# Causal masking of the prompt attention moved from the score matmuls to the exponentiated weights, and the turn of the row maxima rewritten

A Trainium2 kernel in raw Bass, reviewed for correctness before it was run.

## The reference

~~~python
import jax, jax.numpy as jnp
from jax import lax
import numpy as np
D_MODEL = 1024
BATCH = 1
SEQ = 2048
DEPTH = 2
DEC_BATCH = 8
DEC_SEQ = 1
PAST_LEN = 4096
PAGE_SIZE = 128
A_WIDTH = D_MODEL // 2
A_GROUPS = 4
A_GROUP_DIM = A_WIDTH // A_GROUPS
CHUNK = 128
B_WIDTH = D_MODEL // 2
B_BLOCKS = 8
B_BLOCK_DIM = B_WIDTH // B_BLOCKS
CONV_W = 4
LRU_C = 8.0
C_HEADS = 16
C_HEAD_DIM = D_MODEL // C_HEADS
C_WIDTH = C_HEADS * C_HEAD_DIM
Q_BLOCK = 128
ATTN_SCALE = C_HEAD_DIM ** -0.5
IN0 = 3 * A_WIDTH + 2 * B_WIDTH
IN1 = 4 * C_WIDTH + C_HEADS
EPS = 1e-6
kernel_name = "hybrid_gmlp_rglru_fox_step"
def _rmsnorm(x, g):
    xf = x.astype(jnp.float32)
    y = xf * lax.rsqrt(jnp.mean(xf * xf, axis=-1, keepdims=True) + EPS)
    return (y * g.astype(jnp.float32)).astype(x.dtype)
def _gmlp_mix(u, v, v_g, w_s, b_s):
    Bn, L, _ = v.shape
    u = jax.nn.gelu(u).reshape(Bn, L, A_GROUPS, A_GROUP_DIM)
    v = _rmsnorm(jax.nn.gelu(v).reshape(Bn, L, A_GROUPS, A_GROUP_DIM), v_g)
    pad = (-L) % CHUNK
    vp = jnp.pad(v, ((0, 0), (0, pad), (0, 0), (0, 0)))
    nc = (L + pad) // CHUNK
    vc = vp.reshape(Bn, nc, CHUNK, A_GROUPS, A_GROUP_DIM)
    causal = jnp.tril(jnp.ones((CHUNK, CHUNK), dtype=bool))
    w = jnp.where(causal[None], w_s, jnp.zeros_like(w_s))
    s = jnp.einsum('gts,bcsgd->bctgd', w, vc) + jnp.transpose(b_s)[:, :, None]
    s = s.reshape(Bn, nc * CHUNK, A_GROUPS, A_GROUP_DIM)[:, :L]
    return (u * s).reshape(Bn, L, A_WIDTH), v.reshape(Bn, L, A_WIDTH)
def _lin_combine(c1, c2):
    a1, b1 = c1
    a2, b2 = c2
    return a1 * a2, a2 * b1 + b2
def _rglru_mix(xb, conv_buf, h0, conv_w, conv_b, w_r, b_r, w_i, b_i, lam):
    Bn, L, _ = xb.shape
    xpad = jnp.concatenate([conv_buf.astype(xb.dtype), xb], axis=1)
    xc = conv_b
    for tap in range(CONV_W):
        xc = xc + conv_w[tap] * xpad[:, tap:tap + L]
    new_buf = xpad[:, L:]
    xr = xc.reshape(Bn, L, B_BLOCKS, B_BLOCK_DIM)
    r = jax.nn.sigmoid(jnp.einsum('blhi,hij->blhj', xr, w_r) + b_r).reshape(Bn, L, B_WIDTH)
    gi = jax.nn.sigmoid(jnp.einsum('blhi,hij->blhj', xr, w_i) + b_i).reshape(Bn, L, B_WIDTH)
    log_a = -LRU_C * r.astype(jnp.float32) * jax.nn.softplus(-lam.astype(jnp.float32))
    a = jnp.exp(log_a)
    bterm = jnp.sqrt(-jnp.expm1(2.0 * log_a)) * (gi * xc).astype(jnp.float32)
    bterm = bterm.at[:, 0].add(a[:, 0] * h0.astype(jnp.float32))
    _, h = lax.associative_scan(_lin_combine, (a, bterm), axis=1)
    return h.astype(xb.dtype), new_buf, h[:, -1].astype(h0.dtype)
def _layer_ab(x, conv_buf, h0, norm_g, w_in, v_g, w_s, b_s, conv_w, conv_b,
              w_r, b_r, w_i, b_i, lam, w_out):
    xn = _rmsnorm(x, norm_g)
    proj = xn @ w_in
    u, v, ga, xb, gb = jnp.split(
        proj, [A_WIDTH, 2 * A_WIDTH, 3 * A_WIDTH, 3 * A_WIDTH + B_WIDTH], axis=-1)
    a_out, v_rows = _gmlp_mix(u, v, v_g, w_s, b_s)
    b_out, new_buf, h_last = _rglru_mix(xb, conv_buf, h0, conv_w, conv_b, w_r, b_r, w_i, b_i, lam)
    mixed = jnp.concatenate([a_out * jax.nn.silu(ga), b_out * jax.nn.silu(gb)], axis=-1)
    return x + mixed @ w_out, v_rows, new_buf, h_last
def _fox_project(x, norm_g, w_in, b_f, q_g, k_g):
    Bn, L, _ = x.shape
    proj = _rmsnorm(x, norm_g) @ w_in
    q, k, v, g, f = jnp.split(proj, [C_WIDTH, 2 * C_WIDTH, 3 * C_WIDTH, 4 * C_WIDTH], axis=-1)
    q = _rmsnorm(q.reshape(Bn, L, C_HEADS, C_HEAD_DIM), q_g)
    k = _rmsnorm(k.reshape(Bn, L, C_HEADS, C_HEAD_DIM), k_g)
    v = v.reshape(Bn, L, C_HEADS, C_HEAD_DIM)
    logf = jax.nn.log_sigmoid((f + b_f).astype(jnp.float32))
    return q, k, v, g, logf
def _fox_prompt_attention(q, k, v, logf):
    Bn, L, H, hd = q.shape
    nb = L // Q_BLOCK
    ck = jnp.transpose(jnp.cumsum(logf, axis=1), (0, 2, 1))
    qb = q.reshape(Bn, nb, Q_BLOCK, H, hd).transpose(1, 0, 2, 3, 4)
    cqb = ck.reshape(Bn, H, nb, Q_BLOCK).transpose(2, 0, 1, 3)
    key_pos = jnp.arange(L)
    def one_block(args):
        q_i, cq_i, blk = args
        s = jnp.einsum('bqhd,bkhd->bhqk', q_i, k).astype(jnp.float32) * ATTN_SCALE
        s = s + cq_i[..., :, None] - ck[:, :, None, :]
        q_pos = blk * Q_BLOCK + jnp.arange(Q_BLOCK)
        mask = key_pos[None, :] <= q_pos[:, None]
        p = jax.nn.softmax(jnp.where(mask, s, -jnp.inf), axis=-1)
        return jnp.einsum('bhqk,bkhd->bqhd', p.astype(v.dtype), v)
    out = lax.map(one_block, (qb, cqb, jnp.arange(nb)))
    return out.transpose(1, 0, 2, 3, 4).reshape(Bn, L, H * hd)
def _fox_sample_attention(q, k, v, logf, past_k, past_v, past_logf):
    Bn, T, H, hd = q.shape
    P = past_k.shape[1]
    k_all = jnp.concatenate([past_k.astype(k.dtype), k], axis=1)
    v_all = jnp.concatenate([past_v.astype(v.dtype), v], axis=1)
    csum = jnp.cumsum(jnp.concatenate([past_logf.astype(jnp.float32), logf], axis=1), axis=1)
    ck = jnp.transpose(csum, (0, 2, 1))
    cq = ck[:, :, P:]
    s = jnp.einsum('bqhd,bkhd->bhqk', q, k_all).astype(jnp.float32) * ATTN_SCALE
    s = s + cq[..., :, None] - ck[:, :, None, :]
    mask = jnp.arange(P + T)[None, :] <= (P + jnp.arange(T))[:, None]
    p = jax.nn.softmax(jnp.where(mask, s, -jnp.inf), axis=-1)
    out = jnp.einsum('bhqk,bkhd->bqhd', p.astype(v_all.dtype), v_all)
    return out.reshape(Bn, T, H * hd)
def setup_inputs(seed: int = 0) -> dict:
    key = jax.random.key(seed)
    ks = jax.random.split(key, 32)
    n_pages = PAST_LEN // PAGE_SIZE
    used = DEC_BATCH * n_pages
    n_pool = used + max(1, used // 4)
    nrm = lambda k, shape, scale: jax.random.normal(k, shape, jnp.float32) * scale
    page_table = jax.random.permutation(ks[0], n_pool)[:used].reshape(DEC_BATCH, n_pages).astype(jnp.int32)
    a0 = jax.random.uniform(ks[1], (B_WIDTH,), jnp.float32, 0.9, 0.999)
    return {
        "x_prompt": nrm(ks[2], (BATCH, SEQ, D_MODEL), 1.0),
        "x_sample": nrm(ks[3], (DEC_BATCH, DEC_SEQ, D_MODEL), 1.0),
        "state_lru_conv": nrm(ks[4], (DEC_BATCH, CONV_W - 1, B_WIDTH), 1.0),
        "state_lru_h": nrm(ks[5], (DEC_BATCH, B_WIDTH), 0.5),
        "cache_k": nrm(ks[6], (n_pool, PAGE_SIZE, C_HEADS, C_HEAD_DIM), 1.0),
        "cache_v": nrm(ks[7], (n_pool, PAGE_SIZE, C_HEADS, C_HEAD_DIM), 1.0),
        "cache_logf": jax.nn.log_sigmoid(3.0 + nrm(ks[8], (n_pool, PAGE_SIZE, C_HEADS), 1.0)),
        "page_table": page_table,
        "norm0_g": 1.0 + nrm(ks[9], (D_MODEL,), 0.02),
        "w_in0": nrm(ks[10], (D_MODEL, IN0), D_MODEL ** -0.5),
        "gmlp_v_g": 1.0 + nrm(ks[11], (A_GROUPS, A_GROUP_DIM), 0.02),
        "gmlp_w_s": nrm(ks[12], (A_GROUPS, CHUNK, CHUNK), CHUNK ** -0.5),
        "gmlp_b_s": 1.0 + nrm(ks[13], (A_GROUPS, CHUNK), 0.02),
        "lru_conv_w": nrm(ks[14], (CONV_W, B_WIDTH), CONV_W ** -0.5),
        "lru_conv_b": nrm(ks[15], (B_WIDTH,), 0.02),
        "lru_w_r": nrm(ks[16], (B_BLOCKS, B_BLOCK_DIM, B_BLOCK_DIM), B_BLOCK_DIM ** -0.5),
        "lru_b_r": nrm(ks[17], (B_BLOCKS, B_BLOCK_DIM), 0.02),
        "lru_w_i": nrm(ks[18], (B_BLOCKS, B_BLOCK_DIM, B_BLOCK_DIM), B_BLOCK_DIM ** -0.5),
        "lru_b_i": nrm(ks[19], (B_BLOCKS, B_BLOCK_DIM), 0.02),
        "lru_lambda": jnp.log(a0) - jnp.log1p(-a0),
        "w_out0": nrm(ks[20], (A_WIDTH + B_WIDTH, D_MODEL), (A_WIDTH + B_WIDTH) ** -0.5),
        "norm1_g": 1.0 + nrm(ks[21], (D_MODEL,), 0.02),
        "w_in1": nrm(ks[22], (D_MODEL, IN1), D_MODEL ** -0.5),
        "fox_b_f": 3.0 + nrm(ks[23], (C_HEADS,), 0.1),
        "q_norm_g": 1.0 + nrm(ks[24], (C_HEAD_DIM,), 0.02),
        "k_norm_g": 1.0 + nrm(ks[25], (C_HEAD_DIM,), 0.02),
        "w_out1": nrm(ks[26], (C_WIDTH, D_MODEL), C_WIDTH ** -0.5),
    }
def reference(x_prompt, x_sample, state_lru_conv, state_lru_h, cache_k, cache_v, cache_logf,
              page_table, norm0_g, w_in0, gmlp_v_g, gmlp_w_s, gmlp_b_s, lru_conv_w, lru_conv_b,
              lru_w_r, lru_b_r, lru_w_i, lru_b_i, lru_lambda, w_out0, norm1_g, w_in1, fox_b_f,
              q_norm_g, k_norm_g, w_out1):
    yp, ys = x_prompt, x_sample
    Bp = x_prompt.shape[0]
    Bs = x_sample.shape[0]
    for layer in range(DEPTH):
        if layer % 2 == 0:
            ab_params = (norm0_g, w_in0, gmlp_v_g, gmlp_w_s, gmlp_b_s, lru_conv_w, lru_conv_b,
                         lru_w_r, lru_b_r, lru_w_i, lru_b_i, lru_lambda, w_out0)
            conv0 = jnp.zeros((Bp, CONV_W - 1, B_WIDTH), yp.dtype)
            h0 = jnp.zeros((Bp, B_WIDTH), yp.dtype)
            yp, _, lru_conv_p, lru_h_p = _layer_ab(yp, conv0, h0, *ab_params)
            ys, gmlp_v_s, lru_conv_s, lru_h_s = _layer_ab(ys, state_lru_conv, state_lru_h, *ab_params)
        else:
            q, k_p, v_p, g, logf_p = _fox_project(yp, norm1_g, w_in1, fox_b_f, q_norm_g, k_norm_g)
            att = _fox_prompt_attention(q, k_p, v_p, logf_p)
            yp = yp + (att * jax.nn.silu(g)) @ w_out1
            q, k_s, v_s, g, logf_s = _fox_project(ys, norm1_g, w_in1, fox_b_f, q_norm_g, k_norm_g)
            past_k = cache_k[page_table].reshape(Bs, -1, C_HEADS, C_HEAD_DIM)
            past_v = cache_v[page_table].reshape(Bs, -1, C_HEADS, C_HEAD_DIM)
            past_logf = cache_logf[page_table].reshape(Bs, -1, C_HEADS)
            att = _fox_sample_attention(q, k_s, v_s, logf_s, past_k, past_v, past_logf)
            ys = ys + (att * jax.nn.silu(g)) @ w_out1
    return (yp, ys, lru_conv_p, lru_h_p, k_p, v_p, logf_p,
            gmlp_v_s, lru_conv_s, lru_h_s, k_s, v_s, logf_s)
_drawn_inputs = setup_inputs
def setup_inputs(seed=0):
    import zlib
    import numpy as np
    out = dict(_drawn_inputs(seed))
    spreads = {}
    factors = {'gmlp_v_g': 2.724,
     'gmlp_b_s': 8.0,
     'lru_b_r': 8.0,
     'lru_b_i': 6.424,
     'norm1_g': 2.727,
     'q_norm_g': 8.0,
     'k_norm_g': 2.872}
    for name, (base, spread) in spreads.items():
        noise = np.random.default_rng([zlib.crc32(name.encode()), seed]).standard_normal(out[name].shape)
        drawn = base * np.exp(spread * noise) if base else spread * noise
        out[name] = __import__('jax').numpy.asarray(drawn.astype(out[name].dtype))
    for name, factor in factors.items():
        out[name] = (out[name] * factor).astype(out[name].dtype)
    return out
~~~

## The kernel before

This version passed the check below.

Parts that the change does not touch are left out, as marked.

~~~python
import concourse.bass as bass
from concourse import mybir
from contextlib import ExitStack
F32 = mybir.dt.float32
F32R = mybir.dt.float32r
U32 = mybir.dt.uint32
I32 = mybir.dt.int32
ACT = mybir.ActivationFunctionType
ALU = mybir.AluOpType
AX = mybir.AxisListType
ds = bass.ds
P = 128
EPS = 1e-6
LRU_C = 8.0
NEG = -1.0e30
class Shapes:
    def __init__(s, a):
        _, s.T, s.D = a["x_prompt"].shape
        s.B = a["x_sample"].shape[0]
        s.KB = s.D // P
        s.AW = s.D // 2
        s.G = s.AW // P
# ... lines 23 to 37 left out
class Stage:
# ... lines 39 to 45 left out
    def sb(s, n, shape, dt=F32):
        return s.ctx.enter_context(s.nc.sbuf_tensor(f"{s.name}_{n}", shape, dt))
    def ps(s, n, shape):
        return s.ctx.enter_context(s.nc.psum_tensor(f"{s.name}_{n}", shape, F32))
    def sem(s, n):
        s.used.append(s.nc.alloc_semaphore(name=f"{s.name}_{n}"))
# ... lines 52 to 67 left out
def setup(nc, z, a, C):
    with ExitStack() as ctx:
        S = Stage(nc, ctx, "su")
# ... lines 71 to 100 left out
        def _(pool):
# ... lines 102 to 112 left out
            nc.gpsimd.affine_select(out=C.wst[:], in_=C.wst[:], compare_op=ALU.is_ge, fill=0.0, base=0,
                                    pattern=[[0, z.G], [1, P]], channel_multiplier=-1).then_inc(wmask, 1)
            pool.wait_ge(wmask, 1)
        @block.tensor
# ... lines 117 to 155 left out
def tiles_stage(nc, z, C, name, x_of, norm_g=None, xh=None, xl=None, mix=None, w_out=None, x_out=None, lsum=None):
    with ExitStack() as ctx:
        S = Stage(nc, ctx, name)
# ... lines 159 to 192 left out
        def _(sp):
# ... lines 194 to 199 left out
            def load(n, s, rows, col, first):
# ... lines 201 to 205 left out
                if proj:
                    if first is None:
                        sp.wait_ge(mxd if lsum is not None else prd, n - 1)
                    sp.dma_start(mt[:, s, :, 0:rows],
                                 mix[:, ds(col, rows)].rearrange("(k p) t -> p k t", p=P)).then_inc(m_in[s], 16)
# ... lines 211 to 251 left out
        def _(pool):
# ... lines 253 to 256 left out
            if lsum is not None:
                nc.gpsimd.memset(expand[:], 1.0).then_inc(exd, 1)
                pool.wait_ge(exd, 1)
                nc.gpsimd.affine_select(out=expand[:], in_=expand[:], compare_op=ALU.is_ge, fill=0.0, base=0,
                                        pattern=[[1, z.D]], channel_multiplier=-z.HD).then_inc(exd, 1)
                pool.wait_ge(exd, 2)
                nc.gpsimd.affine_select(out=expand[:], in_=expand[:], compare_op=ALU.is_ge, fill=0.0, base=z.HD - 1,
                                        pattern=[[-1, z.D]], channel_multiplier=z.HD).then_inc(exd, 1)
        @block.vector
        def _(dve):
# ... lines 267 to 366 left out
def layer0(nc, z, a, C, xh, xl, mixed, out):
    TILES = 5
    cols = [z.AW, 0, 2 * z.AW, 3 * z.AW, 4 * z.AW]
    wslot = [j % 2 for j in range(TILES)]
    T, TS, TP, CW, NCH = z.T, z.TS, z.TP, z.CW, z.NCH
    WW = TP + z.TAPS - 1
    with ExitStack() as ctx:
        S = Stage(nc, ctx, "l0")
# ... lines 375 to 377 left out
        W = [S.sb(f"w{x}", [P, WW if x == 3 else TP]) for x in range(5)]
# ... lines 379 to 391 left out
        QT = z.NQ + 1
# ... lines 393 to 408 left out
        def _(pool):
            nc.gpsimd.memset(wr[:], 0.0).then_inc(wz, 1)
            nc.gpsimd.memset(wi[:], 0.0).then_inc(wz, 1)
            K = z.TAPS - 1
# ... lines 413 to 431 left out
        def _(pe):
# ... lines 433 to 441 left out
            def chunk(g):
# ... lines 443 to 446 left out
                for q in range(QT):
                    if q >= 2:
                        pe.wait_ge(vcopy, QT * g + q - 1)
                    for t in range(4 if q < z.NQ else 1):
                        n = P if q < z.NQ else z.B
# ... lines 452 to 488 left out
        def _(act):
# ... lines 490 to 497 left out
            def chunk(g):
# ... lines 499 to 506 left out
                for q in range(QT):
                    act.wait_ge(vcopy, QT * g + q + 1)
                    for t in range(4 if q < z.NQ else 1):
                        n = P if q < z.NQ else z.B
# ... lines 511 to 538 left out
        def _(dve):
# ... lines 540 to 547 left out
            CH = 16
            def chunk(g):
# ... lines 550 to 556 left out
                for q in range(QT):
                    dve.wait_ge(vturn, QT * g + q + 1)
                    if q < z.NQ:
                        nc.vector.tensor_copy(W[3][:, 512 * q:512 * q + 512], px[q % 2][:]).then_inc(vcopy, 1)
                    else:
                        nc.vector.tensor_copy(vs[:], px[q % 2][0:z.B, 0:P]).then_inc(vcopy, 1)
                dve.wait_ge(vstd, 2 * g + 2)
                then(g, nc.vector.reciprocal(ss[:, 0:z.NT, 2], ss[:, 0:z.NT, 1]), CH)
                then(g, nc.vector.reciprocal(ss[0:z.B, z.NT, 2:3], ss[0:z.B, z.NT, 1:2]), CH)
                dve.wait_ge(vcopy, QT * g + QT)
                v3 = W[3][:, 0:T].rearrange("p (n d) -> p n d", d=P)
                then(g, nc.vector.tensor_tensor(v3, v3, ss[:, 0:z.NT, 2:3].broadcast_to([P, z.NT, P]), ALU.mult), CH)
# ... lines 569 to 594 left out
                K = z.TAPS - 1
# ... lines 596 to 633 left out
def project1(nc, z, a, C, xh, xl, D, out):
    T, TS, TP, CW, NCH, B = z.T, z.TS, z.TP, z.CW, z.NCH, z.B
    QT = z.NQ + 1
    with ExitStack() as ctx:
        S = Stage(nc, ctx, "p1")
# ... lines 639 to 641 left out
        A = S.sb("a", [P, TP])
        Bk = S.sb("b", [P, TP])
        R = [S.sb(f"r{x}", [P, TP]) for x in range(2)]
# ... lines 645 to 656 left out
        NK = 1 + QT
        @block.sync
        def _(sp):
# ... lines 660 to 662 left out
            def store_rows(p, x, name):
                for q in range(z.NQ):
# ... lines 665 to 669 left out
                    sp.dma_start(out[name + "_prompt"][0, 512 * q:512 * q + 512, ds(2 * p, 2), :].rearrange("(t r) h d -> r t (h d)", r=P),
                                 rows[:, n % 2]).then_inc(rst[n % 2], 16)
            def pair(p, last=False):
                for j in range(1, 4):
                    weights(p, j)
# ... lines 675 to 684 left out
        def _(pool):
# ... lines 686 to 703 left out
            pool.wait_ge(fdve, 4)
            pool.dma_start(D.nck[:], R[1][0:z.H, 0:T]).then_inc(fst, 16)
            pool.wait_ge(fcopy, 3)
            pool.dma_start(out["logf_prompt"][0].rearrange("(t r) h -> r t h", r=P),
                           rows[:, 0].rearrange("p t n -> p (t n)")[:, 0:z.NT * z.H].rearrange("p (t h) -> p t h", h=z.H)).then_inc(fst, 16)
            pool.dma_start(out["logf_sample"][:, 0, :], srow[:, 0, 0:z.H]).then_inc(fst, 16)
            pool.wait_ge(fst, 48)
            for sm, n in ((hst, 32 * z.PAIRS), (lst, 32 * z.PAIRS), (gst, 16 * z.PAIRS), (srst, 48 * z.PAIRS),
                          (rst0, 16 * z.NQ * z.PAIRS), (rst1, 16 * z.NQ * z.PAIRS)):
                pool.wait_ge(sm, n)
        @block.tensor
        def _(pe):
# ... lines 716 to 725 left out
            def sums(p, x):
# ... lines 727 to 731 left out
                for c in range(NCH):
                    if c >= 3:
                        pe.wait_ge(rooted, 2 * NCH * p + x * NCH + c - 2)
                    nc.tensor.matmul(px[c % 3][:, 0:CW], C.pairsum[:], R[x][:, c * CW:(c + 1) * CW], start=True, stop=True).then_inc(ssum, 1)
            def turn_quad(src, q, bank, done):
                for t in range(4 if q < z.NQ else 1):
# ... lines 738 to 757 left out
            def pair(p):
# ... lines 759 to 762 left out
                pe.wait_ge(normed, 2 * p + 1)
                nc.tensor.transpose(px[1][0:B, 0:P], A[:, T:TS], C.ident[:]).then_inc(turn, 1)
                sums(p, 1)
                project(p, 3, lambda c: turns(p, c))
# ... lines 767 to 769 left out
            for x in range(2):
# ... lines 771 to 773 left out
                last.then_inc(fturn, 1)
            nc.tensor.transpose(px[2][0:B, 0:z.H], A[0:z.H, T:TS], C.ident[0:z.H, 0:z.H]).then_inc(fturn, 1)
        @block.scalar
        def _(act):
# ... lines 778 to 801 left out
            def root(p, x):
                for c in range(NCH):
                    act.wait_ge(ssum, 2 * NCH * p + x * NCH + c + 1)
                    nc.scalar.activation(R[x][:, c * CW:(c + 1) * CW], px[c % 3][:, 0:CW], ACT.Sqrt, scale=1.0 / z.HD,
                                         bias=C.eps[:]).then_inc(rooted, 1)
            def pair(p, last=False):
                split_hi(p, 1)
                act.wait_ge(rcopy, NK * p)
# ... lines 810 to 835 left out
            N = z.PAIRS
# ... lines 837 to 850 left out
        def _(dve):
# ... lines 852 to 865 left out
            def k_rows(p):
                for q in range(QT):
# ... lines 868 to 872 left out
                    else:
                        nc.vector.tensor_copy(srow[:, 1], px[2 - q % 2][0:B, 0:P]).then_inc(rcopy, 1)
            def pair(p, last=False):
                for j in range(1, 4):
                    split_lo(p, j)
# ... lines 878 to 890 left out
            N = z.PAIRS
# ... lines 892 to 912 left out
def past(nc, z, a, C, out):
    with ExitStack() as ctx:
        S = Stage(nc, ctx, "pa")
        NG = z.B // z.SB
        idx = S.sb("idx", [z.GP, NG], I32)
        L = S.sb("l", [z.GP, NG, P * z.H])
# ... lines 919 to 934 left out
        def _(pool):
            nc.gpsimd.memset(ones[:], 1.0).then_inc(made, 1)
            nc.gpsimd.memset(later[:], 1.0).then_inc(made, 1)
            nc.gpsimd.memset(C.decay[:, :, :, z.PG:z.PX], NEG).then_inc(made, 1)
            pool.wait_ge(made, 3)
            nc.gpsimd.affine_select(out=later[:], in_=later[:], compare_op=ALU.is_gt, fill=0.0, base=0,
                                    pattern=[[-1, z.GP]], channel_multiplier=1).then_inc(made, 1)
            pool.wait_ge(made, 4)
            lv = later[:].rearrange("q (b g) -> q b g", g=z.PG)
            nc.gpsimd.affine_select(out=lv, in_=lv, compare_op=ALU.is_ge, fill=0.0, base=z.PG - 1,
                                    pattern=[[z.PG, z.SB], [0, z.PG]], channel_multiplier=-1).then_inc(made, 1)
            pool.wait_ge(idx_in, 16 * NG)
            for n in range(NG):
# ... lines 948 to 951 left out
        def _(pe):
            pe.wait_ge(made, 5)
            for n in range(NG):
                pe.wait_ge(totd, n + 1)
# ... lines 956 to 967 left out
        def _(dve):
            dve.wait_ge(made, 1)
            dve.wait_ge(l_in, 16 * NG)
            for n in range(NG):
# ... lines 972 to 993 left out
            dve.wait_ge(new_in, 16)
            dve.wait_ge(made, 3)
            nc.vector.tensor_scalar(C.decay[0:1, :, :, z.PG:z.PX].rearrange("p b h o -> p (b h o)"), lnew[:], -1.0, None,
                                    ALU.mult).then_inc(copied, 1)
            dve.wait_ge(copied, m + 1)
def attention(nc, z, a, C, D, out):
    T, TS, B, H, HD, PG, PX = z.T, z.TS, z.B, z.H, z.HD, z.PG, z.PX
    NC = T // 512
    HR = HD + 1
    NS = 2 * sum(4 * (c + 1) for c in range(NC))
    NLD = 10
    VG = PG // 4
    KX = (PG // 2 + 1, PG // 2)
    VI = PG // 4 + 1
    with ExitStack() as ctx:
        S = Stage(nc, ctx, "at")
        Q1 = [S.sb(f"q1_{s}", [P, T], F32R) for s in range(2)]
        Q2 = [S.sb(f"q2_{s}", [HR, T], F32R) for s in range(2)]
        K1 = [S.sb(f"k1_{s}", [P, T], F32R) for s in range(2)]
        K2 = [S.sb(f"k2_{s}", [HR, T], F32R) for s in range(2)]
        KM = [S.sb(f"km_{s}", [HR, T], F32R) for s in range(2)]
        V = [S.sb(f"v_{s}", [P, z.NT, HR]) for s in range(2)]
        SG = [S.sb(f"sg_{s}", [HD, T]) for s in range(2)]
        W = [S.sb(f"w_{x}", [P, 512]) for x in range(3)]
        og = [S.sb(f"og_{x}", [HR, 512]) for x in range(2)]
        mx = S.sb("mx", [P, 2, 4, NC])
        mneg = S.sb("mneg", [P, 2, 4])
        maskf = S.sb("maskf", [P, P])
        maskr = S.sb("maskr", [P, P], F32R)
        identr = S.sb("identr", [P, P], F32R)
        pt = S.sb("pt", [1, B * PG], I32)
        kp = S.sb("kp", [P, 4, z.D])
        vp = S.sb("vp", [P, 2, 4, z.D])
        qb = S.sb("qb", [P, z.D])
        sc = S.sb("sc", [P, H, PX])
        sd = S.sb("sd", [P, H, PX])
        sw = S.sb("sw", [P, PX, 32])
        smx = S.sb("smx", [P, H])
        smh = S.sb("smh", [H, 1])
        smd = S.sb("smd", [H, H])
        onesh = S.sb("onesh", [H, P])
        l4 = S.sb("l4", [P, 4, 32])
        rl = S.sb("rl", [P, 2])
        headmask = S.sb("headmask", [P, z.D])
        cm = S.sb("cm", [P, z.D])
        atts = S.sb("atts", [P, z.KB, B])
        sgs = S.sb("sgs", [P, z.KB, B])
        ones = S.sb("ones", [H, B])
        MX = [S.ps(f"mx{x}", [P, 512]) for x in range(2)]
        ST = [S.ps(f"st{x}", [P, 512]) for x in range(2)]
        O = S.ps("o", [P, 512])
        MR = S.ps("mr", [1, 512])
        CV = S.ps("cv", [P, 2, 512])
        (mdone, mread, mnd, mrd, rowd, qk, ex, pv, oed, oea, onesd, pt_in, knew_in, vnew_in, qb_in, kred, sdd,
         smaxd, sall, ssub, sexp, ssum, sl4, slmm, srcp, vdone, vmask, vatt, vcopy, made, masked, sgs_in, fin, fst, sl1, rlw, dvm, sdiag, sspread, smhd) = S.sems(
            "max_product max_read max_neg max_turned max_row scores weights summed left_dve left_act ones_set table_in knew_in vnew_in"
            " qb_in k_reduced decayed smax sall ssub sexp ssum sl4 slsum srcp vpages vmasked vatt vcopied made masked sgs_in final fstored sl1 rl_bounded masks_rounded sdiag sspread smhd")
        ld = S.sems("head_in0 head_in1")
        ogst = S.sems("out_stored0 out_stored1")
        kmul = S.sems("k_times_q_pool k_times_q_dve")
        k_in = S.sems("k_in0 k_in1 k_in2 k_in3")
        v_in = S.sems("v_in0 v_in1")
        def segments(u):
            return [(u, j, seg) for j in range(4) for seg in range(u % NC + 1)]
        def first_step(u):
            return sum(len(segments(x)) for x in range(u))
        LEAD = first_step(2)
        head_start = []
        for u in range(2):
            head_start += [("M", *x, first_step(u) + y) for y, x in enumerate(segments(u))] + [("MN", u), ("MR", u)]
        tail = [("SM",), ("SA",), ("SB",), ("SC",), ("SS",), ("SE",), ("SL",), ("SX",), ("SR",)] \
            + [("VG", r) for r in range(VG)] + [("VN",), ("VM",), ("VA",), ("VC",)]
        def schedule(keys, values, last):
            side_k = [(("KM", g), ("KR", g)) for g in range(PX)] + [(("SD",),)] if keys else []
            side_v = [(w,) for w in tail] if values else []
            loads = {first_step(s * NC) + 2 + x: ("LD", s, x) for s in range(1 if last else 2) for x in range(NLD)}
            ends = range(2, 2 * NC if last else 2 * NC + 2)
            todo = [x for u in ends for x in segments(u)]
            seq, n, done, turn_at = [], 0, 0, {}
            pending = []
            for u in range(2 * NC):
                c = u % NC
                for kb in range(4 * (c + 1)):
                    if n in loads:
                        seq.append(loads[n])
                    seq += [("MR", v) for v in turn_at.pop(n, [])]
                    seq.append(("QK", u, kb, n))
                    pace = 0
                    for v in ends:
                        owed = sum(len(segments(x)) for x in range(2, v + 1)) - done
                        if first_step(v) - 3 > n:
                            pace = max(pace, -(-owed // (first_step(v) - 3 - n)))
                        else:
                            pace = max(pace, owed)
                    for _ in range(pace):
                        if done == len(todo) or todo[done][0] > u + 2:
                            break
                        v, j, seg = todo[done]
                        seq.append(("M", v, j, seg, LEAD + done))
                        done += 1
                        if done == len(todo) or todo[done][0] != v:
# ... lines 1095 to 1118 left out
        def times_query(eng, ops, i, g):
# ... lines 1120 to 1123 left out
            if g < 2:
                eng.wait_ge(qb_in, 16 * (i + 1))
            ops.tensor_tensor(kp[:, g % 4], kp[:, g % 4], qb[:], ALU.mult).then_inc(kmul[g % 2], 1)
        def iterations(eng, body):
# ... lines 1128 to 1134 left out
        def _(sp):
# ... lines 1136 to 1138 left out
            def query(b):
                sp.dma_start(qb[:], D.qs[ds(b, 1), :].rearrange("o d -> (o d)").partition_broadcast(P)).then_inc(qb_in, 16)
            def run(i, seq, first, last):
                for w in seq:
# ... lines 1143 to 1171 left out
            def values(b, r, end):
                if end and r > VG - 2:
                    return
                wait_apart(sp, vdone, VI * b + r + 1, pt_in, 16)
                if r < VG - 2:
                    value_group(b, r + 2)
# ... lines 1178 to 1196 left out
            for r in range(VG):
                values(B - 1, r, True)
            sp.dma_start(sgs[:], D.sg[:, T:TS].rearrange("(k p) b -> p k b", p=P)).then_inc(sgs_in, 16)
            sp.wait_ge(fin, 2)
            sp.dma_start(D.att[:, T:TS].rearrange("(k p) b -> p k b", p=P), atts[:]).then_inc(fst, 16)
            sp.dma_start(D.lsum[:, T:TS], ones[:]).then_inc(fst, 16)
            sp.wait_ge(fst, 32)
        @block.gpsimd
        def _(pool):
            nc.gpsimd.memset(sw[:], 0.0).then_inc(made, 1)
            for s in range(2):
                nc.gpsimd.memset(V[s][:, :, HD:HR], 1.0).then_inc(made, 1)
            nc.gpsimd.memset(ones[:], 1.0).then_inc(made, 1)
            nc.gpsimd.memset(onesh[:], 1.0).then_inc(made, 1)
            nc.gpsimd.memset(headmask[:], 1.0).then_inc(masked, 1)
            nc.gpsimd.memset(maskf[:], 0.0).then_inc(masked, 1)
            pool.wait_ge(masked, 2)
            nc.gpsimd.affine_select(out=maskf[:], in_=maskf[:], compare_op=ALU.is_ge, fill=NEG, base=0,
                                    pattern=[[-1, P]], channel_multiplier=1).then_inc(masked, 1)
            for base, mult, off in ((0, 1, 0), (HD - 1, -1, 0)):
                for x in range(4):
                    pool.wait_ge(masked, (3 if mult == 1 else 7) + x)
                    hm = headmask[32 * x:32 * x + 32, :]
                    nc.gpsimd.affine_select(out=hm, in_=hm, compare_op=ALU.is_ge, fill=0.0, base=base,
                                            pattern=[[mult, z.D]], channel_multiplier=-mult * HD).then_inc(masked, 1)
            pool.wait_ge(masked, 11)
            for s in range(2):
                nc.gpsimd.memset(K2[s][HD:HR].bitcast(F32), 1.0).then_inc(made, 1)
                nc.gpsimd.memset(Q2[s][HD:HR].bitcast(F32), 1.0).then_inc(onesd, 1)
            pool.wait_ge(made, 7)
            pool.wait_ge(onesd, 2)
            def run(i, seq, first):
                pages = 0
                for w in seq:
                    if w[0] == "KM" and w[1] % 2 == 0:
                        times_query(pool, nc.gpsimd, i, w[1])
                        pages += 1
                    elif w[0] == "OE":
                        u = w[1]
                        h, c, s = 2 * i + u // NC, u % NC, u % 2
                        wait_apart(pool, oed, 2 * NC * i + u + 1, made, 7)
                        pool.dma_start(D.att[ds(HD * h, HD), 512 * c:512 * c + 512], og[s][0:HD]).then_inc(ogst[s], 16)
                        wait_apart(pool, oea, 2 * NC * i + u + 1, made, 7)
                        pool.dma_start(D.lsum[ds(h, 1), 512 * c:512 * c + 512], og[s][HD:HR]).then_inc(ogst[s], 16)
                    elif w[0] == "LD" and w[2] == 0:
                        s = w[1]
                        if not (first and s == 0):
                            wait_apart(pool, kmul[0], KX[0] * i + pages, made, 7)
                            wait_apart(pool, pv, NS * i + s * (NS // 2), made, 7)
                            nc.gpsimd.memset(Q2[1 - s][HD:HR].bitcast(F32), 1.0).then_inc(onesd, 1)
                            pool.wait_ge(onesd, 2 * i + 2 + s)
            iterations(pool, run)
            run(B, tail, False)
            pool.wait_ge(ogst[0], 32 * NC * B)
            pool.wait_ge(ogst[1], 32 * NC * B)
        @block.tensor
        def _(pe):
            def run(i, seq, first):
                for w in seq:
                    if w[0] == "M":
                        _, u, j, seg, m = w
                        c, s = u % NC, u // NC % 2
                        if j == 0 and seg == 0 and c == 0:
                            it = i + u // (2 * NC)
                            pe.wait_ge(ld[s], 16 * NLD * (it + 1))
                            pe.wait_ge(onesd, 2 if first and u < 2 * NC else 2 * it + 1 + s)
                        if m >= 2:
                            pe.wait_ge(mread, NS * i + m - 1)
                        t = 4 * c + j
                        wd = 512 if seg < c else (j + 1) * P
                        last = nc.tensor.matmul(MX[m % 2][:, 0:wd], Q2[s][0:HR, t * P:(t + 1) * P], KM[s][0:HR, seg * 512:seg * 512 + wd],
                                                start=True, stop=seg < c)
                        if seg == c:
                            last = nc.tensor.matmul(MX[m % 2][:, j * P:(j + 1) * P], identr[:], maskr[:], start=False, stop=True)
                        last.then_inc(mdone, 1)
                    elif w[0] == "MR":
                        u = w[1]
                        pe.wait_ge(mnd, 2 * NC * i + u + 1)
                        pe.wait_ge(rowd, 2 * NC * i + u)
                        for j in range(4):
                            last = nc.tensor.matmul(MR[0:1, j * P:(j + 1) * P], mneg[:, u % 2, j:j + 1], C.ident[:], start=True, stop=True)
                        last.then_inc(mrd, 1)
                    elif w[0] == "QK":
                        _, u, kb, n = w
                        c, s = u % NC, u // NC
                        j = max(0, kb - 4 * c)
                        q0, wd = 512 * c + P * j, 512 - P * j
                        pe.wait_ge(ex, NS * i + max(0, n - 1))
                        if kb == 0:
                            pe.wait_ge(rowd, 2 * NC * i + u + 1)
                        ks = slice(kb * P, (kb + 1) * P)
                        nc.tensor.matmul(ST[n % 2][:, 0:wd], K1[s][:, ks], Q1[s][:, q0:q0 + wd], start=True, stop=False)
                        diagonal = kb >= 4 * c
                        last = nc.tensor.matmul(ST[n % 2][:, 0:wd], K2[s][:, ks], Q2[s][:, q0:q0 + wd], start=False, stop=not diagonal)
                        if diagonal:
                            last = nc.tensor.matmul(ST[n % 2][:, 0:P], maskr[:], identr[:], start=False, stop=True)
                        last.then_inc(qk, 1)
                    elif w[0] == "PV":
                        _, u, kb, n = w
                        c, s = u % NC, u // NC
                        j = max(0, kb - 4 * c)
                        pe.wait_ge(ex, NS * i + n + 1)
                        if kb == 0:
                            pe.wait_ge(oed, 2 * NC * i + u)
                            pe.wait_ge(oea, 2 * NC * i + u)
                        nc.tensor.matmul(O[0:HR, P * j:512], V[s][:, kb, :], W[n % 3][:, 0:512 - P * j],
                                         start=(kb == 0), stop=(kb == 4 * c + 3)).then_inc(pv, 1)
                    elif w[0] == "SA":
                        pe.wait_ge(smaxd, i)
                        nc.tensor.transpose(CV[0:H, 0, 0:P], smx[:], C.ident[:]).then_inc(sall, 1)
                    elif w[0] == "SC":
                        pe.wait_ge(sdiag, i)
                        nc.tensor.matmul(CV[:, 1, 0:H], onesh[:], smd[:], start=True, stop=True).then_inc(sspread, 1)
                    elif w[0] == "SX":
                        pe.wait_ge(sl4, i)
                        nc.tensor.matmul(CV[:, 0, 0:1], l4[:].rearrange("p l r -> p (l r)"), C.onescol[:], start=True, stop=True).then_inc(slmm, 1)
                    elif w[0] in ("VG", "VN"):
                        r = w[1] if w[0] == "VG" else PG // 4
                        if r == 0:
                            pe.wait_ge(sexp, i)
                            pe.wait_ge(srcp, i)
                        if w[0] == "VG":
                            pe.wait_ge(v_in[r % 2], 64 * ((VG // 2) * (i - 1) + r // 2 + 1))
                        else:
                            pe.wait_ge(vnew_in, 16 * i)
                        for half in range(z.D // 512):
                            for g in range(4 if w[0] == "VG" else 1):
                                src = vp[:, r % 2, g]
                                last = nc.tensor.matmul(CV[32 * g:32 * g + 32, half, :], sw[:, 4 * r + g, :],
                                                        src[:, 512 * half:512 * half + 512], start=(r == 0),
                                                        stop=(r == (PG // 4 if g == 0 else PG // 4 - 1)))
                        last.then_inc(vdone, 1)
                    elif w[0] == "VA":
                        pe.wait_ge(vmask, i)
                        for k in range(z.KB):
                            last = nc.tensor.matmul(CV[:, 0, k:k + 1], cm[:, k * P:(k + 1) * P], C.onescol[:], start=True, stop=True)
                        last.then_inc(vatt, 1)
            pe.wait_ge(made, 7)
            pe.wait_ge(dvm, 2)
            iterations(pe, run)
            run(B, tail, False)
        @block.scalar
        def _(act):
            def run(i, seq, first):
                for w in seq:
                    if w[0] == "QK":
                        _, u, kb, n = w
                        c = u % NC
                        wd = 512 - P * max(0, kb - 4 * c)
                        wait_apart(act, qk, NS * i + n + 1, made, 1)
                        nc.scalar.activation(W[n % 3][:, 0:wd], ST[n % 2][:, 0:wd], ACT.Exp,
                                             bias=C.nckt[:, kb, ds(2 * i + u // NC, 1)]).then_inc(ex, 1)
                    elif w[0] == "MR":
                        u = w[1]
                        c, s = u % NC, u // NC % 2
                        act.wait_ge(mrd, 2 * NC * i + u + 1)
                        nc.scalar.activation(Q2[s][HD:HR, 512 * c:512 * c + 512], MR[0:1, :], ACT.Copy).then_inc(rowd, 1)
                    elif w[0] == "OE":
                        u = w[1]
                        act.wait_ge(pv, NS * i + sum(4 * (x % NC + 1) for x in range(u + 1)))
                        act.wait_ge(ogst[u % 2], 32 * (NC * i + u // 2))
                        nc.scalar.activation(og[u % 2][HD:HR, :], O[HD:HR, :], ACT.Copy).then_inc(oea, 1)
                    elif w[0] == "LD" and w[2] >= NLD - 2:
                        _, s, x = w
                        if not (first and s == 0):
                            wait_apart(act, oed, 2 * NC * i + s * NC, made, 1)
                        head_load(act, 2 * i + 1 + s, 1 - s, x)
                    elif w[0] == "SE":
                        act.wait_ge(ssub, i)
                        nc.scalar.activation(sw[:, :, 0:H].rearrange("p g h -> p h g"), sd[:], ACT.Exp).then_inc(sexp, 1)
            for x in range(NLD - 2, NLD):
                head_load(act, 0, 0, x)
            act.wait_ge(made, 1)
            iterations(act, run)
            run(B, tail, False)
        @block.vector
        def _(dve):
            def run(i, seq, first):
                for w in seq:
                    if w[0] == "M":
                        _, u, j, seg, m = w
                        wd = 512 if seg < u % NC else (j + 1) * P
                        dve.wait_ge(mdone, NS * i + m + 1)
                        nc.vector.reduce_max(mx[:, u % 2, j, seg:seg + 1], MX[m % 2][:, 0:wd], AX.X).then_inc(mread, 1)
                    elif w[0] == "MN":
                        u = w[1]
                        dve.wait_ge(mread, NS * i + sum(4 * (x % NC + 1) for x in range(u + 1)))
                        nc.vector.tensor_reduce(mneg[:, u % 2, :], mx[:, u % 2, :, 0:u % NC + 1], AX.X, ALU.max, negate=True).then_inc(mnd, 1)
                    elif w[0] == "OE":
                        u = w[1]
                        c, s = u % NC, u // NC
                        dve.wait_ge(pv, NS * i + sum(4 * (x % NC + 1) for x in range(u + 1)))
                        dve.wait_ge(ogst[u % 2], 32 * (NC * i + u // 2))
                        nc.vector.tensor_tensor(og[u % 2][0:HD, :], O[0:HD, :], SG[s][:, 512 * c:512 * c + 512], ALU.mult).then_inc(oed, 1)
# ... lines 1391 to 1396 left out
                    elif w[0] == "SD":
                        dve.wait_ge(kred, PX * i + PX)
                        if not first:
                            dve.wait_ge(sexp, i)
                        nc.vector.tensor_tensor(sd[:], sc[:], C.decay[:, ds(i, 1)].rearrange("p o h g -> p (o h) g"), ALU.add).then_inc(sdd, 1)
                    elif w[0] == "SM":
                        dve.wait_ge(sdd, i)
                        nc.vector.reduce_max(smx[:], sd[:], AX.X).then_inc(smaxd, 1)
                    elif w[0] == "SB":
                        dve.wait_ge(sall, i)
                        nc.vector.reduce_max(smh[:], CV[0:H, 0, 0:P], AX.X).then_inc(smhd, 1)
                        dve.wait_ge(smhd, i)
                        nc.vector.tensor_scalar(smd[:], C.ident[0:H, 0:H], smh[:], None, ALU.mult).then_inc(sdiag, 1)
                    elif w[0] == "SS":
                        dve.wait_ge(sspread, i)
                        nc.vector.tensor_tensor(sd[:], sd[:], CV[:, 1, 0:H].rearrange("p (h o) -> p h o", o=1).broadcast_to([P, H, PX]),
                                                ALU.subtract).then_inc(ssub, 1)
                    elif w[0] == "SL":
                        dve.wait_ge(sexp, i)
                        nc.vector.reduce_sum(l4[:, 0, :], sw[:].rearrange("p g r -> p r g"), AX.X).then_inc(sl1, 1)
                        dve.wait_ge(sl1, i)
                        nc.vector.tensor_copy(l4[:, 1:4, :], l4[:, 0:1, :].broadcast_to([P, 3, 32])).then_inc(sl4, 1)
                    elif w[0] == "SR":
                        dve.wait_ge(slmm, i)
                        nc.vector.tensor_scalar(rl[:, 0:1], CV[:, 0, 0:1], 1e-30, None, ALU.max).then_inc(rlw, 1)
                        dve.wait_ge(rlw, i)
                        nc.vector.reciprocal(rl[:, 1:2], rl[:, 0:1]).then_inc(srcp, 1)
                    elif w[0] == "VM":
                        dve.wait_ge(vdone, VI * i)
                        nc.vector.scalar_tensor_tensor(out=cm[:], in0=CV[:].rearrange("p a b -> p (a b)"), scalar=rl[:, 1:2],
                                                       in1=headmask[:], op0=ALU.mult, op1=ALU.mult).then_inc(vmask, 1)
                    elif w[0] == "VC":
                        dve.wait_ge(vatt, i)
                        nc.vector.tensor_copy(atts[:, :, ds(i - 1, 1)].rearrange("p k o -> p (k o)"), CV[:, 0, 0:z.KB]).then_inc(vcopy, 1)
            dve.wait_ge(masked, 3)
            nc.vector.tensor_copy(maskr[:], maskf[:]).then_inc(dvm, 1)
            nc.vector.tensor_copy(identr[:], C.ident[:]).then_inc(dvm, 1)
            dve.wait_ge(masked, 11)
            iterations(dve, run)
            run(B, tail, False)
            dve.wait_ge(sgs_in, 16)
            dve.wait_ge(vcopy, B)
            nc.vector.tensor_tensor(atts[:], atts[:], sgs[:], ALU.mult).then_inc(fin, 2)
class Names:
    pass
def hybrid_step(nc, a, out):
    z = Shapes(a)
    C, D = Names(), Names()
    def dram(n, shape, dt=F32):
        return nc.dram_tensor(n, shape, dt, kind="Internal").ap()
# ... lines 1447 to 1460 left out
    with ExitStack() as common:
        S = Stage(nc, common, "c")
# ... lines 1463 to 1468 left out
        with ExitStack() as both:
            S = Stage(nc, both, "x")
# ... lines 1471 to 1473 left out
            with ExitStack() as first:
                S = Stage(nc, first, "c0")
# ... lines 1476 to 1487 left out
        with ExitStack() as second:
            S = Stage(nc, second, "c1")
# ... lines 1490 to 1493 left out
def kernel(**inputs):
# ... lines 1495 to 1500 left out
    for name, value in inputs.items():
        v = _np.ascontiguousarray(value)
        arrays[f"in_{name}_dram"] = v
        a[name] = nc.dram_tensor(f"in_{name}_dram", v.shape, _mybir.dt.from_np(v.dtype), kind="ExternalInput").ap()
    (_, T, D), B = inputs["x_prompt"].shape, inputs["x_sample"].shape[0]
    K, W = inputs["state_lru_conv"].shape[1:]
    H, HD = inputs["cache_k"].shape[2:]
# ... lines 1508 to 1511 left out
    for name, shape in shapes:
        out[name] = nc.dram_tensor(f"out_{name}_dram", shape, _mybir.dt.float32, kind="ExternalOutput").ap()
# ... lines 1514 to 1518 left out
~~~

## The change

The change removes the third matmul that added the causal mask to every diagonal score block in PSUM. GpSimd now zeroes the future keys in the exponentiated weights with one `affine_select` per diagonal block, and a new semaphore `causal` hands the block to the weighted-sum matmul. The four identity matmuls that turn the row maxima into a row become PE transposes. The aim is less TensorE work per head for the same result.

~~~diff
--- before.py
+++ after.py
@@ -1044,18 +1044,20 @@
         O = S.ps("o", [P, 512])
         MR = S.ps("mr", [1, 512])
         CV = S.ps("cv", [P, 2, 512])
         (mdone, mread, mnd, mrd, rowd, qk, ex, pv, oed, oea, onesd, pt_in, knew_in, vnew_in, qb_in, kred, sdd,
-         smaxd, sall, ssub, sexp, ssum, sl4, slmm, srcp, vdone, vmask, vatt, vcopy, made, masked, sgs_in, fin, fst, sl1, rlw, dvm, sdiag, sspread, smhd) = S.sems(
+         smaxd, sall, ssub, sexp, ssum, sl4, slmm, srcp, vdone, vmask, vatt, vcopy, made, masked, sgs_in, fin, fst, sl1, rlw, dvm, sdiag, sspread, smhd, causal) = S.sems(
             "max_product max_read max_neg max_turned max_row scores weights summed left_dve left_act ones_set table_in knew_in vnew_in"
-            " qb_in k_reduced decayed smax sall ssub sexp ssum sl4 slsum srcp vpages vmasked vatt vcopied made masked sgs_in final fstored sl1 rl_bounded masks_rounded sdiag sspread smhd")
+            " qb_in k_reduced decayed smax sall ssub sexp ssum sl4 slsum srcp vpages vmasked vatt vcopied made masked sgs_in final fstored sl1 rl_bounded masks_rounded sdiag sspread smhd causal")
         ld = S.sems("head_in0 head_in1")
         ogst = S.sems("out_stored0 out_stored1")
         kmul = S.sems("k_times_q_pool k_times_q_dve")
         k_in = S.sems("k_in0 k_in1 k_in2 k_in3")
         v_in = S.sems("v_in0 v_in1")
         def segments(u):
             return [(u, j, seg) for j in range(4) for seg in range(u % NC + 1)]
+        def diagonals(u, kb):
+            return 4 * u + kb - 4 * (u % NC) + 1
         def first_step(u):
             return sum(len(segments(x)) for x in range(u))
         LEAD = first_step(2)
         head_start = []
@@ -1230,8 +1232,13 @@
                 for w in seq:
                     if w[0] == "KM" and w[1] % 2 == 0:
                         times_query(pool, nc.gpsimd, i, w[1])
                         pages += 1
+                    elif w[0] == "PV" and w[2] >= 4 * (w[1] % NC):
+                        _, u, kb, n = w
+                        wait_apart(pool, ex, NS * i + n + 1, made, 7)
+                        nc.gpsimd.affine_select(out=W[n % 3][:, 0:P], in_=W[n % 3][:, 0:P], compare_op=ALU.is_ge, fill=0.0, base=0,
+                                                pattern=[[1, P]], channel_multiplier=-1).then_inc(causal, 1)
                     elif w[0] == "OE":
                         u = w[1]
                         h, c, s = 2 * i + u // NC, u % NC, u % 2
                         wait_apart(pool, oed, 2 * NC * i + u + 1, made, 7)
@@ -1273,9 +1280,9 @@
                         u = w[1]
                         pe.wait_ge(mnd, 2 * NC * i + u + 1)
                         pe.wait_ge(rowd, 2 * NC * i + u)
                         for j in range(4):
-                            last = nc.tensor.matmul(MR[0:1, j * P:(j + 1) * P], mneg[:, u % 2, j:j + 1], C.ident[:], start=True, stop=True)
+                            last = nc.tensor.transpose(MR[0:1, j * P:(j + 1) * P], mneg[:, u % 2, j:j + 1], C.ident[:])
                         last.then_inc(mrd, 1)
                     elif w[0] == "QK":
                         _, u, kb, n = w
                         c, s = u % NC, u // NC
@@ -1285,18 +1292,17 @@
                         if kb == 0:
                             pe.wait_ge(rowd, 2 * NC * i + u + 1)
                         ks = slice(kb * P, (kb + 1) * P)
                         nc.tensor.matmul(ST[n % 2][:, 0:wd], K1[s][:, ks], Q1[s][:, q0:q0 + wd], start=True, stop=False)
-                        diagonal = kb >= 4 * c
-                        last = nc.tensor.matmul(ST[n % 2][:, 0:wd], K2[s][:, ks], Q2[s][:, q0:q0 + wd], start=False, stop=not diagonal)
-                        if diagonal:
-                            last = nc.tensor.matmul(ST[n % 2][:, 0:P], maskr[:], identr[:], start=False, stop=True)
-                        last.then_inc(qk, 1)
+                        nc.tensor.matmul(ST[n % 2][:, 0:wd], K2[s][:, ks], Q2[s][:, q0:q0 + wd], start=False, stop=True).then_inc(qk, 1)
                     elif w[0] == "PV":
                         _, u, kb, n = w
                         c, s = u % NC, u // NC
                         j = max(0, kb - 4 * c)
-                        pe.wait_ge(ex, NS * i + n + 1)
+                        if kb >= 4 * c:
+                            pe.wait_ge(causal, 8 * NC * i + diagonals(u, kb))
+                        else:
+                            pe.wait_ge(ex, NS * i + n + 1)
                         if kb == 0:
                             pe.wait_ge(oed, 2 * NC * i + u)
                             pe.wait_ge(oea, 2 * NC * i + u)
                         nc.tensor.matmul(O[0:HR, P * j:512], V[s][:, kb, :], W[n % 3][:, 0:512 - P * j],
~~~

## The check

The check is the build for the chip, then a run in the instruction-level simulator with its race detector on. The run must end, and the outputs must be finite and agree with the reference within bounds. The ways it can end:

A. it passes
B. a data race: two accesses to the same memory (SBUF, PSUM or DRAM) that nothing orders, a PSUM bank conflict among them
C. a semaphore race: a wait that different increments can meet, or an increment or clear that is not ordered with a wait and can change what the wait sees
D. deadlock or hang: instructions wait on each other for ever, whether the build finds the cycle, the simulator stops, or the run times out
E. NaN or inf turns up in an output or on the way
F. wrong values: finite, but they differ from the reference by more than the check allows
G. a read of memory that was never written or still holds another tile's data, or an access out of bounds
H. the build refuses the kernel: no space, an operand or instruction that the hardware rules do not allow, or a check of the builder such as low-precision accumulation
I. the chip stops the program with an error

## The review, before the run

**Mask geometry.** `ST` has keys on partitions and queries on the free axis. The first `P` columns start at `q0 = 512*c + P*j`, so they are the diagonal block. `pattern=[[1, P]], channel_multiplier=-1` with `is_ge` keeps q - k >= 0, which is causal. Columns past `P` belong to later queries and need no mask. The row sum comes from the ones column of `V` in the same matmul, so it also sees the zeroed weights. Safe.

**Counts on `causal`.** Each `u` has four diagonal steps and there are `2*NC` values of `u`, so one iteration adds `8*NC` = 32. `diagonals(u, kb)` runs from 1 at u=0, kb=0 to 32 at u=7, kb=15. It matches `8 * NC * i + diagonals(u, kb)` on every trip. Only Pool increments `causal` and only ACT increments `ex`. The tail holds no PV. Safe.

**Buffer `W[n % 3]`.** ACT writes it and increments `ex`. Pool waits for `NS * i + n + 1`, rewrites 128 columns and increments `causal`. PE waits and reads. ACT's next write, at n+3, waits on `qk`, which PE raises after PV(n) in program order. Pool's write is therefore ordered before ACT's overwrite through PE. Off-diagonal steps keep the old wait. With NS=80 the slots wrap unevenly between iterations, but the same chain through PE holds.

**Deadlock.** All engines walk one `seq`. Pool's PV depends on ACT's earlier QK, and PE's PV depends on Pool's PV. The tight place is Pool's LD with s=1, which waits for `pv` to reach `NS*i + 40`. Step 39 is diagonal, so its select must precede that LD. LD is placed at step 42. Three `W` buffers imply a PV lag of at most two, which puts PV(39) after QK(41) and before the LD. Pool's KM already gated DVE through KR, so that coupling is old. Probably safe, though the lines that flush `pending` are not shown.

**Transposes into `MR`.** Input is [128, 1] fp32, output [1, 128] fp32, with the operand order the matmul had. Four fp32 transposes into one bank are ordinary overwrites, and other stages do the same. `maskr` and `identr` are still needed by M and still set. Safe.

**Numerics of Exp.** This place deserves the least trust. The subtracted row maximum comes from M, which still adds `maskr`, so it covers causal keys only. Earlier, future keys reached Exp with -1e30 added. Now they reach `ACT.Exp` with nothing bounding them from above.

Inputs are scaled: `q_norm_g` by 8 and `k_norm_g` by 2.872. A normalised q has length about 64 and k about 23, so scores after the 1/8 scale have a standard deviation near 23.

The decay term also turns positive for future keys. The forget logit is about N(3, 2.7²), so mean -logf is near 0.32 per step, or about 40 over 127 steps.

For query 0 the maximum is the single score of key 0. The exponent for a late key in the block is roughly 23·2.2 + 32 - 23·z0, about 83 - 23·z0. The fp32 limit is 88.7. Over 16 heads about half should exceed it in query 0 alone, and the next few rows and blocks add more. `W` will contain +inf between the Exp and the select.

The select replaces rather than multiplies, so inf becomes 0 and no NaN should follow. The final outputs should match the reference. The outcome turns on whether the simulator objects to a non-finite instruction result. The rest of the kernel takes care to avoid such values (`NEG = -1.0e30`, the `1e-30` bound before the reciprocal), and this is the one step that now produces them.

Without such a check, nothing else found here would fail.

Chances: A 0.41, B 0.03, C 0.01, D 0.04, E 0.46, F 0.02, G 0.01, H 0.02, I 0.00.

Forecast: E.

## The result

The version produced NaN or inf.

~~~text
NonfiniteError: dt.float32@at_st0_set:[[512, 128], [1, 512]]_acted has 2 nonfinite elements, 0.0030517578125%
~~~

## The repair

A later version passed the same check. Against the failing version:

~~~diff
--- before.py
+++ after.py
@@ -1039,30 +1039,28 @@
         atts = S.sb("atts", [P, z.KB, B])
         sgs = S.sb("sgs", [P, z.KB, B])
         ones = S.sb("ones", [H, B])
         MX = [S.ps(f"mx{x}", [P, 512]) for x in range(2)]
         ST = [S.ps(f"st{x}", [P, 512]) for x in range(2)]
         O = S.ps("o", [P, 512])
         MR = S.ps("mr", [1, 512])
         CV = S.ps("cv", [P, 2, 512])
         (mdone, mread, mnd, mrd, rowd, qk, ex, pv, oed, oea, onesd, pt_in, knew_in, vnew_in, qb_in, kred, sdd,
-         smaxd, sall, ssub, sexp, ssum, sl4, slmm, srcp, vdone, vmask, vatt, vcopy, made, masked, sgs_in, fin, fst, sl1, rlw, dvm, sdiag, sspread, smhd, causal) = S.sems(
+         smaxd, sall, ssub, sexp, ssum, sl4, slmm, srcp, vdone, vmask, vatt, vcopy, made, masked, sgs_in, fin, fst, sl1, rlw, dvm, sdiag, sspread, smhd) = S.sems(
             "max_product max_read max_neg max_turned max_row scores weights summed left_dve left_act ones_set table_in knew_in vnew_in"
-            " qb_in k_reduced decayed smax sall ssub sexp ssum sl4 slsum srcp vpages vmasked vatt vcopied made masked sgs_in final fstored sl1 rl_bounded masks_rounded sdiag sspread smhd causal")
+            " qb_in k_reduced decayed smax sall ssub sexp ssum sl4 slsum srcp vpages vmasked vatt vcopied made masked sgs_in final fstored sl1 rl_bounded masks_rounded sdiag sspread smhd")
         ld = S.sems("head_in0 head_in1")
         ogst = S.sems("out_stored0 out_stored1")
         kmul = S.sems("k_times_q_pool k_times_q_dve")
         k_in = S.sems("k_in0 k_in1 k_in2 k_in3")
         v_in = S.sems("v_in0 v_in1")
         def segments(u):
             return [(u, j, seg) for j in range(4) for seg in range(u % NC + 1)]
-        def diagonals(u, kb):
-            return 4 * u + kb - 4 * (u % NC) + 1
         def first_step(u):
             return sum(len(segments(x)) for x in range(u))
         LEAD = first_step(2)
         head_start = []
         for u in range(2):
             head_start += [("M", *x, first_step(u) + y) for y, x in enumerate(segments(u))] + [("MN", u), ("MR", u)]
         tail = [("SM",), ("SA",), ("SB",), ("SC",), ("SS",), ("SE",), ("SL",), ("SX",), ("SR",)] \
             + [("VG", r) for r in range(VG)] + [("VN",), ("VM",), ("VA",), ("VC",)]
         def schedule(keys, values, last):
@@ -1227,23 +1225,18 @@
                 nc.gpsimd.memset(Q2[s][HD:HR].bitcast(F32), 1.0).then_inc(onesd, 1)
             pool.wait_ge(made, 7)
             pool.wait_ge(onesd, 2)
             def run(i, seq, first):
                 pages = 0
                 for w in seq:
                     if w[0] == "KM" and w[1] % 2 == 0:
                         times_query(pool, nc.gpsimd, i, w[1])
                         pages += 1
-                    elif w[0] == "PV" and w[2] >= 4 * (w[1] % NC):
-                        _, u, kb, n = w
-                        wait_apart(pool, ex, NS * i + n + 1, made, 7)
-                        nc.gpsimd.affine_select(out=W[n % 3][:, 0:P], in_=W[n % 3][:, 0:P], compare_op=ALU.is_ge, fill=0.0, base=0,
-                                                pattern=[[1, P]], channel_multiplier=-1).then_inc(causal, 1)
                     elif w[0] == "OE":
                         u = w[1]
                         h, c, s = 2 * i + u // NC, u % NC, u % 2
                         wait_apart(pool, oed, 2 * NC * i + u + 1, made, 7)
                         pool.dma_start(D.att[ds(HD * h, HD), 512 * c:512 * c + 512], og[s][0:HD]).then_inc(ogst[s], 16)
                         wait_apart(pool, oea, 2 * NC * i + u + 1, made, 7)
                         pool.dma_start(D.lsum[ds(h, 1), 512 * c:512 * c + 512], og[s][HD:HR]).then_inc(ogst[s], 16)
                     elif w[0] == "LD" and w[2] == 0:
                         s = w[1]
@@ -1287,27 +1280,28 @@
                         _, u, kb, n = w
                         c, s = u % NC, u // NC
                         j = max(0, kb - 4 * c)
                         q0, wd = 512 * c + P * j, 512 - P * j
                         pe.wait_ge(ex, NS * i + max(0, n - 1))
                         if kb == 0:
                             pe.wait_ge(rowd, 2 * NC * i + u + 1)
                         ks = slice(kb * P, (kb + 1) * P)
                         nc.tensor.matmul(ST[n % 2][:, 0:wd], K1[s][:, ks], Q1[s][:, q0:q0 + wd], start=True, stop=False)
-                        nc.tensor.matmul(ST[n % 2][:, 0:wd], K2[s][:, ks], Q2[s][:, q0:q0 + wd], start=False, stop=True).then_inc(qk, 1)
+                        diagonal = kb >= 4 * c
+                        last = nc.tensor.matmul(ST[n % 2][:, 0:wd], K2[s][:, ks], Q2[s][:, q0:q0 + wd], start=False, stop=not diagonal)
+                        if diagonal:
+                            last = nc.tensor.matmul(ST[n % 2][:, 0:P], maskr[:], identr[:], start=False, stop=True)
+                        last.then_inc(qk, 1)
                     elif w[0] == "PV":
                         _, u, kb, n = w
                         c, s = u % NC, u // NC
                         j = max(0, kb - 4 * c)
-                        if kb >= 4 * c:
-                            pe.wait_ge(causal, 8 * NC * i + diagonals(u, kb))
-                        else:
-                            pe.wait_ge(ex, NS * i + n + 1)
+                        pe.wait_ge(ex, NS * i + n + 1)
                         if kb == 0:
                             pe.wait_ge(oed, 2 * NC * i + u)
                             pe.wait_ge(oea, 2 * NC * i + u)
                         nc.tensor.matmul(O[0:HR, P * j:512], V[s][:, kb, :], W[n % 3][:, 0:512 - P * j],
                                          start=(kb == 0), stop=(kb == 4 * c + 3)).then_inc(pv, 1)
                     elif w[0] == "SA":
                         pe.wait_ge(smaxd, i)
                         nc.tensor.transpose(CV[0:H, 0, 0:P], smx[:], C.ident[:]).then_inc(sall, 1)
                     elif w[0] == "SC":
~~~

## Which parts matter

Each of these was run through the same check:

- only the part of the repair at lines 1236 to 1240 (from `elif w[0] == "PV" and w[2] >= 4 * (w[1] % NC):`) of the failing version: produced NaN or inf, as before
- only the part of the repair at lines 1296 to 1296 (from `nc.tensor.matmul(ST[n % 2][:, 0:wd], K2[s][:, ks], Q2[s][:, q0:q0 + wd`) of the failing version: passed the check
- only the part of the repair at lines 1301 to 1304 (from `if kb >= 4 * c:`) of the failing version: produced NaN or inf, as before

## Why

The fault is the removal of the mask from the diagonal score block before the exponential. The failing version closes the score sum with `nc.tensor.matmul(ST[n % 2][:, 0:wd], K2[s][:, ks], Q2[s][:, q0:q0 + wd], start=False, stop=True).then_inc(qk, 1)` and no longer adds `maskr`. ScalarE then runs `ACT.Exp` over all `wd` columns, future keys included.

The subtracted row maximum bounds the exponent for causal keys, not for later ones. The row maximum comes from the M products, which still add `maskr` with `MX[m % 2][:, j * P:(j + 1) * P], identr[:], maskr[:]`. The negated maximum reaches the scores through the last row of `Q2`. It bounds every key at or before the query and says nothing of later keys. Before the change those keys had about `NEG = -1.0e30` added, and Exp gave zero.

The inputs leave ample room for overflow.

- `q_norm_g` is scaled by 8 and `k_norm_g` by 2.872. A normalised query has length near 64 and a key near 23, so scores after the factor 1/8 spread by about 23.
- The reference's `- ck` term favours later keys inside the block, by about 0.3 per position on average.
- Early queries take their maximum over very few keys. A late key in the same block can therefore exceed that maximum by more than 88.7, where fp32 exp overflows.

The message fits this. Its name ends in `_acted` and carries `at_st0`, so it concerns an activation that reads `ST[0]`. Two elements in 128 × 512 = 65536 are 0.0030517578125 %, so the step was full width, with `j` = 0. Every `u` takes a multiple of four steps, so the step with `kb` = 4c always has even `n` and uses `ST[0]` at width 512. The other full-width steps, `kb` < 4c, hold only causal keys, which the maximum bounds. The bad values therefore lie, by inference, in the future-key triangle of a `j` = 0 diagonal block.

The order of events explains why the select cannot help. Pool waits for `ex`, which Exp raises, before `affine_select` writes zeros. The simulator reports the activation itself, so the later clean-up comes too late.

The part of the repair that counts is the one at the QK step. It restores `nc.tensor.matmul(ST[n % 2][:, 0:P], maskr[:], identr[:], start=False, stop=True)` on diagonal blocks. That part alone passed. It is a cure and not a silencing: the future keys enter Exp near -1e30 and the overflow never arises.

The other parts have nothing to do with the fault. Removing only Pool's `affine_select`, or only PE's wait on `causal`, gave the same kind of failure. In the passing part run the select and the `causal` waits were still in place. The counts on `causal` and the order on `W` therefore pass this check, and the select spoils no weight that the outputs need. Whether it zeroes every future key is not shown, because in that run Exp had already given zero for those keys. The PE transposes into `MR` stay in the repaired version and are also cleared. Dropping the `causal` semaphore and `diagonals` is tidying.

The evidence does not settle which head or which `u` raised the message. It does not say whether the two values were inf or NaN, though finite scores into Exp point to +inf. It also does not show whether the final outputs would have been right had the simulator continued: not run.

## On a chip

Whether a chip's outputs would go wrong is not shown. The Trainium skill's "ScalarE: Activation LUTs" says that exp overflows far positive, so a non-finite or saturated value could reach `W`. If the select then replaces it by its 0.0 fill, as the code asks, no trace need remain, but no page or run above shows how the chip's select treats such a value.

## The review in hindsight

The forecast was right. The deciding step was to ask what bounds the input of Exp: "The subtracted row maximum comes from M, which still adds `maskr`, so it covers causal keys only." The review then put numbers to the scaled inputs and to the decay term, and reached an exponent around the fp32 limit. It also foresaw that inf would sit in `W` "between the Exp and the select"; the message places non-finite values at the activation that fills `W`.

The remaining doubt, 0.41 on a pass, came from one open question: whether the simulator objects to a non-finite value that is overwritten before use. The review stated that question openly, and the code printed above could not answer it, though item E of the check names a NaN or inf "on the way"; the message settled it.

The findings of safety on `causal`, `W`, the mask geometry and the transposes agree with the part run that kept them all and passed, though with the scores masked first that run could not show that the select zeroes every future key. The statement that the final outputs should match was not tested by any run, because the simulator stopped first.

## What to carry to other kernels

When a mask moves from before an exponential to after it, work out the largest exponent over the masked entries too. A row maximum taken over unmasked entries does not bound them. Use the scales of the actual inputs and the rows whose maximum covers the fewest entries. Zeroing the result later does not satisfy a check that reports non-finite values at the instruction that makes them.
